# A change to a kernel

A Trainium2 kernel in raw Bass for eight cores. Each change is traced through the code before it is run; then its result is given, and at the end why.

## The inputs

From the reference program:

~~~python
D_MODEL = 2048
BATCH = 16
SEQ = 2048
DEPTH = 2
WIDTH_POOL = D_MODEL // 4
WIDTH_CONV = (3 * D_MODEL) // 8
WIDTH_SGU = D_MODEL - WIDTH_POOL - WIDTH_CONV
POOL_WINDOWS = (2, 4, 8, 16)
N_POOL_GROUPS = len(POOL_WINDOWS)
POOL_GROUP_DIM = WIDTH_POOL // N_POOL_GROUPS
CONV_WIDTH = 31
N_SGU_HEADS = 6
SGU_HEAD_DIM = WIDTH_SGU // N_SGU_HEADS
CHUNK = 128
D_FF = 4 * D_MODEL
IN_WIDTH = WIDTH_POOL + 2 * WIDTH_CONV + 2 * WIDTH_SGU
N_MOD = 6
LN_EPS = 1e-5
ALPHA = (2.0 * DEPTH) ** 0.25
BETA = (8.0 * DEPTH) ** -0.25
MOD_INIT = 0.5
kernel_name = 'hybrid_pool_conv_sgu_deepnorm_block'
def setup_inputs(seed: int = 0) -> dict:
    key = jax.random.key(seed)
    ks = jax.random.split(key, 24)
    f32 = jnp.float32
    nrm = lambda k, shape, s: jax.random.normal(k, shape, f32) * s
    L, D = DEPTH, D_MODEL
    return {
        'x': nrm(ks[0], (BATCH, SEQ, D), 1.0),
        'c': nrm(ks[1], (BATCH, D), 1.0),
        'w_mod': nrm(ks[2], (L, D, N_MOD * D), MOD_INIT * D ** -0.5),
        'b_mod': nrm(ks[3], (L, N_MOD * D), 0.02),
        'w_in': nrm(ks[4], (L, D, IN_WIDTH), D ** -0.5),
        'w_pool': nrm(ks[5], (L, N_POOL_GROUPS, POOL_GROUP_DIM, POOL_GROUP_DIM), POOL_GROUP_DIM ** -0.5),
        'ls_pool': 1.0 + nrm(ks[6], (L, WIDTH_POOL), 0.02),
        'conv_w': nrm(ks[7], (L, CONV_WIDTH, WIDTH_CONV), CONV_WIDTH ** -0.5),
        'conv_b': nrm(ks[8], (L, WIDTH_CONV), 0.02),
        'ln_conv_g': 1.0 + nrm(ks[9], (L, WIDTH_CONV), 0.02),
        'ln_conv_b': nrm(ks[10], (L, WIDTH_CONV), 0.02),
        'w_sgu': nrm(ks[11], (L, N_SGU_HEADS, CHUNK, CHUNK), CHUNK ** -0.5),
        'b_sgu': 1.0 + nrm(ks[12], (L, N_SGU_HEADS, CHUNK), 0.02),
        'ln_sgu_g': 1.0 + nrm(ks[13], (L, WIDTH_SGU), 0.02),
        'ln_sgu_b': nrm(ks[14], (L, WIDTH_SGU), 0.02),
        'w_out': nrm(ks[15], (L, D, D), BETA * D ** -0.5),
        'ln_mix_g': 1.0 + nrm(ks[16], (L, D), 0.02),
        'ln_mix_b': nrm(ks[17], (L, D), 0.02),
        'w_ff1': nrm(ks[18], (L, D, D_FF), D ** -0.5),
        'w_ff2': nrm(ks[19], (L, D_FF, D), BETA * D_FF ** -0.5),
        'ln_ff_g': 1.0 + nrm(ks[20], (L, D), 0.02),
        'ln_ff_b': nrm(ks[21], (L, D), 0.02),
    }
~~~

## The kernel

This version passes the check below. Parts that the changes do not touch are left out, as marked.

~~~python
import numpy as np
import concourse.bass as bass
import concourse.mybir as mybir
from concourse.bass_utils import run_bass_kernel_spmd
from contextlib import ExitStack
F32 = mybir.dt.float32
BF16 = mybir.dt.bfloat16
U8 = mybir.dt.uint8
I32 = mybir.dt.int32
AF = mybir.ActivationFunctionType
ALU = mybir.AluOpType
D = 2048
KC = 16
T = 512
L_ALL = 2
SEQ = 2048
UE = 4096
ZE = 4096
CE = 2560
KE = 2048
NCV = 12
PIECE = 2048
NPIECE = 8
ALPHA = (2.0 * L_ALL) ** 0.25
EPS = 1e-5
EPSM = EPS / (ALPHA * ALPHA)
NCORES = 8
NGC = 192
NMU = NGC // 2
U_A, U_GV, U_ZU, U_OUT, U_F1, U_F2 = 0, 2, 8, 11, 19, 51
NU = 83
NSU = 56
NPASS = 4
NHX = 4
COL = {1: 0, 2: 1, 5: 2, 6: 3, 7: 4, 3: 5, 4: 6}
PPN = (("lncg", 6), ("lncb", 6), ("lnsg", 6), ("lnsb", 6), ("ls", 4),
       ("lnmg", 16), ("lnmb", 16), ("lnfg", 16), ("lnfb", 16), ("cb", 48))
NPP = L_ALL * sum(n for _, n in PPN)
HALO = 4
HW = 64 + HALO
SHM, S1M, GMA, SHF, S1F, GFA = range(6)
NBANK = 6
SUMB, SQB = 6, 7
class Sem:
    def __init__(self, h):
        self.h, self.n = h, 0
class Events:
    def __init__(self, old):
        self.old, self.new = old, {}
    def up(self, sem, by, *names):
        sem.n += by
        for name in names:
            assert name not in self.new, name
            self.new[name] = (sem.h, sem.n)
        return sem.h, by
    def at(self, name):
        if self.old is None:
            return None
        return self.old[name]
class Engine:
    def __init__(self, e, ev):
        self.e, self.ev, self.seen = e, ev, {}
    def wait_ge(self, name):
        got = self.ev.at(name)
        if got is not None and self.seen.get(got[0].name, 0) < got[1]:
            self.e.wait_ge(got[0], got[1])
            self.seen[got[0].name] = got[1]
class Plan:
    def __init__(self, npair):
        self.npair = npair
        self.raw = []
        self.units = []
        self.begin, self.end = {}, {}
        self.rr = 0
        self.uses = [0] * NBANK
        self.turns = {}
        self.f = 0
        self.ln = 0
        self.held = {}
    def bank(self):
        i = self.rr % NBANK
        self.rr += 1
        self.uses[i] += 1
        return i, self.uses[i]
    def turn(self, buf, *names):
        was = self.turns.get(buf, ())
        self.turns[buf] = names
        return was
    def unit(self, kind, g, store=False):
        i = len(self.units)
        self.units.append((kind, g, store))
        self.begin.setdefault(len(self.raw), []).append(i)
        return i
    def done(self, i, *names):
        self.end.setdefault(len(self.raw), []).append((i, names))
    def add(self, *step):
        self.raw.append(step)
    def steps(self):
        out, live, last = [], {}, {}
        freed, fetched, stored = {}, {}, set()
        self.place = {}
        issued = 0
        def fill():
            nonlocal issued
            while issued < len(self.units):
                kind, g, keep = self.units[issued]
                size = 1 if kind == "s" else 4
                busy = {p for i in live for p in self.place[i]}
                spots = [p for p in range(0, NPIECE, size) if not busy & set(range(p, p + size))]
                if not spots:
                    return
                lo = min(spots, key=lambda p: max(last.get(p + d, -1) for d in range(size)))
                cnt = fetched.get((kind, g), 0)
                fetched[(kind, g)] = cnt + 1
                how, store = "load", False
                if kind in ("m", "f"):
                    how = "cast"
                elif kind in ("w", "z"):
                    late = kind == "z" or g % NU < U_F1
                    how = "cast" if cnt <= late else "load"
                    store = how == "cast" and cnt == late
                if store:
                    stored.add(issued)
                self.place[issued] = tuple(range(lo, lo + size))
                was = sorted({w for p in self.place[issued] for w in freed.get(p, ())}, key=str)
                out.append(("unit", issued, kind, g, lo, how, store, was))
                for p in self.place[issued]:
                    last[p] = issued
                live[issued] = True
                issued += 1
        for n, step in enumerate(self.raw):
            for i in self.begin.get(n, ()):
                fill()
                assert issued > i, (i, issued, step)
            out.append(step)
            for i, names in self.end.get(n, ()):
                live.pop(i)
                for p in self.place[i]:
                    freed[p] = tuple(names) + ((("stored", i),) if i in stored else ())
                fill()
        assert issued == len(self.units)
        return out
class Bg:
    def __init__(self, items, s0, s1):
        self.items, self.s0, self.s1, self.done = items, s0, s1, 0
    def pump(self, i):
        want = len(self.items) * (i + 1 - self.s0) / float(self.s1 - self.s0)
        while self.done < len(self.items) and self.done < want:
            self.items[self.done]()
            self.done += 1
    def flush(self):
        while self.done < len(self.items):
            self.items[self.done]()
            self.done += 1
def make_plan(npair):
    P = Plan(npair)
    NP_ = L_ALL * npair
    def mod(u):
        i = P.unit("m", u)
        P.done(i, ("mod_pe", u))
        P.add("mod", u, i, P.bank())
    def stat(n, sub, b, oc, pos):
        si = pos % 2
        sqt = (si, P.turn(("sq", si), ("acq", n, sub, b, pos))) if pos > 0 else None
        prev = P.first.get(b)
        if pos == 0:
            P.first[b] = oc
        P.add("stat", n, sub, b, oc, pos, prev, sqt)
    P.first = {}
    def stats():
        i = P.ln
        P.ln += 1
        return i, P.turn("stat", ("ln_last", i)), P.turn(("t", 0), ("recip", i))
    def main_ln(n, sub, b, extra):
        idx = []
        def begin():
            idx.append(stats())
        items = [lambda: None, lambda: (begin(), P.add("sa", n, sub, b, idx[0])),
                 lambda: P.add("sb", idx[0], float(D), 1), lambda: None, lambda: P.add("sc", idx[0][0])]
        for kc in range(KC):
            items.append(lambda kc=kc: P.add("norm", n, sub, b, kc, idx[0][0]))
            if extra[kc] is not None:
                items.append(extra[kc])
        return items
    def ln_mix(n, b):
        return main_ln(n, 0, b, [lambda kc=kc: P.add("h", n, 1, b, kc) for kc in range(KC)])
    def ln_ff(n, b):
        extra = [None] * KC
        for q in range(4):
            extra[q * 4 + 3] = lambda q=q: P.add("park", n, b, q)
        return main_ln(n, 1, b, extra)
    def hstream(n):
        def ld(i):
            P.add("hld", n, i, P.turn(("hx", i % NHX), ("h", n, 0, i // KC, i % KC)))
        def use(i):
            P.add("huse", n, i)
            if i + NHX < 2 * KC:
                ld(i + NHX)
        return [lambda: [ld(i) for i in range(NHX)]] + [lambda i=i: use(i) for i in range(2 * KC)]
    def plain_ff(n):
        return n % npair == 0
    def pair(n):
        l, p = n // npair, n % npair
        first = p == 0
        plain = plain_ff(n)
        ticks, att, bgs = [], {}, []
        def at(t, fn):
            att.setdefault(t, []).append(fn)
        def held(key, kind, g, begin):
            if begin:
                P.held[key] = P.unit(kind, g)
            return P.held[key]
        def gate(b, c):
            i = held("in", "w", l * NU + U_GV + c, b == 0)
            P.add("gate", n, b, c, i, P.bank(), P.turn(("ft", b), ("val", n, b, c)))
        def val(b, c):
            i = P.held["in"]
            if b == 1:
                P.done(i, ("val_pe", n, 1, c))
            P.add("val", n, b, c, i, P.bank(), P.turn(("hp", b), ("hs", n, b, c)))
        def cload(u):
            P.add("cload", n, u, "cast" if p < 2 else "load", p == 1)
        def conv(u):
            P.add("conv", n, u, P.bank(), P.turn(("co", u % 2), ("cs", n, u)))
            for v in (u + 1,) if u < 3 else (4, 5) if u == 3 else (u + 2,):
                if v < NCV:
                    cload(v)
        def csq(b, c):
            P.add("csq", n, b, c, P.turn(("hp", c % 2), ("cstat", n, b, c)))
        cln = {}
        def cstats(b, c):
            if c == 0:
                cln[b] = stats()
            P.add("cstat", n, b, c, cln[b])
        def conv_ln(b):
            def two(c):
                for k in (c, c + 1):
                    P.add("cnorm", n, b, k, cln[b][0], P.turn(("at", k % 2), ("silu", n, b, k)))
                for k in (c, c + 1):
                    P.add("silu", n, b, k)
            return [lambda: P.add("sb", cln[b], 768.0, 0), lambda: None, lambda: P.add("sc", cln[b][0])] + [
                lambda c=c: two(c) for c in range(0, 6, 2)]
        def pool(b, g):
            i = held("in", "w", l * NU + U_A + g // 2, g % 2 == 0 and b == 0)
            if g % 2 == 1 and b == 1:
                P.done(i, ("a_pe", n, b, g))
            P.add("a", n, b, g, i, P.bank(), P.turn(("at", b), ("pooled", n, b, g), ("ahalo", n, b, g)),
                  P.turn(("ft", 0), ("pooled", n, b, g)), P.turn(("ft", 1), ("pooled", n, b, g)))
        def zv(b, tb, i3):
            i = held("z", "z", l * 3 + i3, b == 0 and tb == 0)
            if b == 1 and tb == 3:
                P.done(i, ("zv_pe", n, b, tb, i3))
            P.add("zv", n, b, tb, i3, i, P.bank())
        def zu(b, h):
            i = held("in", "w", l * NU + U_ZU + h // 2, h % 2 == 0 and b == 0)
            if h % 2 == 1 and b == 1:
                P.done(i, ("zu_pe", n, b, h))
            P.add("zu", n, b, h, i, P.bank())
        def out(b, oc, begin, end):
            i = held("out", "w", l * NU + U_OUT + oc // 2, begin)
            if end:
                P.done(i, ("out_pe", n, b, oc))
            bank = P.bank()
            P.add("out", n, b, oc, i, bank)
            P.add("resid", n, 0, b, oc, bank, 0, True)
            stat(n, 0, b, oc, oc)
        def ff1(b, q, i, half, unit, names):
            j = half * 8 + i
            f = P.f % 2
            P.f += 1
            if names:
                P.done(unit, ("ff1_pe", n, q, b, j), *names[1:])
            P.add("ff1", n, q, b, j, half, unit, P.bank(), f, P.turn(("ft", f), ("f", n, q, b, j)))
        def ff2(b, q, i, half, unit, names):
            oc = half * 8 + i
            if names:
                P.done(unit, ("ff2_pe", n, q, b, oc), *names[1:])
            bank = P.bank()
            P.add("ff2", n, q, b, oc, half, unit, bank)
            P.add("resid", n, 1, b, oc, bank, q, q == NPASS - 1)
            if q == NPASS - 1:
                stat(n, 1, b, oc, 2 * i + half)
        def prep(su, unit):
            P.add("prep", l, su, unit, su % 2, P.turn(("st", su % 2), ("sstored", l, su)))
        def ff1_plain(q):
            def tick(i, b, half, begin, end):
                g = l * NU + U_F1 + q * 8 + i
                kind = "w" if q == 0 else "f"
                unit = held("ff", kind, g, begin)
                su = (q - 1) * 8 + i
                ff1(b, q, i, half, unit, end and ((0,) if q == 0 else (0, ("astored", l, su), ("prep", l, su))))
                if begin and q > 0:
                    prep(su, unit)
                if q == 0 and not plain and b == 1 and half == 1:
                    P.add("fcomb", n, q, i)
# ... lines 296 to 304 left out
        def ff2_plain(q):
            def tick(i, k):
                b, half = k % 2, k // 2
                g = l * NU + U_F2 + q * 8 + i
                su = 24 + q * 8 + i
                unit = held("ff", "f", g, k == 0)
                ff2(b, q, i, half, unit, (0, ("astored", l, su), ("prep", l, su)) if k == 3 else None)
                if k == 0:
                    prep(su, unit)
            for i in range(8):
                for k in range(4):
                    ticks.append(lambda i=i, k=k: tick(i, k))
        class Block:
            def __init__(self, typ, q, i):
                self.typ, self.q, self.i = typ, q, i
                self.su = (q - 1) * 8 + i if typ == 1 else 24 + q * 8 + i
                self.key = (n, typ, q, i)
# ... lines 322 to 353 left out
        def chain(blocks):
            order = []
            for k, blk in enumerate(blocks):
                order += [(blk, 2), (blk, 5)]
                if k:
                    order += [(blocks[k - 1], 7), (blocks[k - 1], 6)]
                order += [(blk, 1), (blk, 4), (blk, 3)]
            order += [(blocks[-1], 7), (blocks[-1], 6)]
            for blk, m in order:
                ticks.append(lambda blk=blk, m=m: blk.product(m))
# ... lines 364 to 370 left out
            at(4 * c + 10, lambda c=c: conv(2 * c + 1))
            for b in range(2):
                at(4 * c + 12, lambda b=b, c=c: P.add("ycload", n, b, c))
        at(4, lambda: cload(0))
        at(31, lambda: P.add("hgsave", n))
        for g in range(4):
            for b in range(2):
# ... lines 378 to 414 left out
        else:
# ... lines 416 to 418 left out
            bgs.append(Bg([lambda k=k: P.add("hcomb2", n, k) for k in range(8)], 132, 164))
            for q in range(NPASS):
                last = len(ticks)
                chain([Block(2, q, i) for i in range(8)]
                      + [Block(1, q + 1, i) for i in range(8) if q + 1 < NPASS])
        if n < NP_ - 1:
            bgs.append(Bg(hstream(n + 1), last + 1, len(ticks) - 2))
# ... lines 426 to 428 left out
        mods = lambda us: [lambda u=u: mod(u) for u in us]
# ... lines 430 to 432 left out
            bgs.append(Bg(mods(range(40, 48)), 108, 158))
        elif l == 0:
            a, z = 48 + 48 * (p - 1) // (npair - 1), 48 + 48 * p // (npair - 1)
            bgs.append(Bg(mods(range(a, z)), 4, 66))
        at(10, lambda: P.add("consts", l, n, P.bank(), P.bank()))
        P.add("constload", l, n)
        P.add("hghalo", n)
        for i, f in enumerate(ticks):
            f()
            for a in att.get(i, ()):
                a()
# ... lines 444 to 447 left out
            b_.flush()
        assert max(att) < len(ticks)
    P.nt = P.nr = 0
    P.add("setup")
    for b in range(2):
        for q in range(4):
            P.add("xload", 0, b, q)
# ... lines 455 to 466 left out
def build_program(npair):
    P = make_plan(npair)
    steps = P.steps()
    old = None
    for _ in range(2):
        nc, old = emit(npair, P, steps, old)
    return nc
def emit(npair, P, steps, old):
    nc = bass.Bass("TRN2", target_bir_lowering=False, dynamic_dma_scratch_size=4096)
    ntile = 2 * npair
    def dram(name, shape, dt, kind):
        return nc.dram_tensor(name, shape, dt, kind=kind).ap()
# ... lines 479 to 495 left out
    ev = Events(old)
    es = ExitStack()
    with es:
        def sem(name):
            return Sem(es.enter_context(nc.semaphore(name)))
        pe, act, dve, pool, sp = (Engine(e, ev) for e in (nc.tensor, nc.scalar, nc.vector, nc.gpsimd, nc.sync))
        pe_done, act_done, dve_done, pool_done = (sem(f"{x}_done") for x in ("pe", "act", "dve", "pool"))
        consts_in = [sem(f"consts_in{i}") for i in range(3)]
        unit_hw = [sem(f"unit_hw{i}") for i in range(NPIECE)]
        unit_sw = [sem(f"unit_sw{i}") for i in range(NPIECE)]
        stored = [sem(f"stored{i}") for i in range(NPIECE)]
        const_in = sem("const_in")
        conv_hw = [sem(f"conv_hw{i}") for i in range(2)]
        conv_sw = [sem(f"conv_sw{i}") for i in range(2)]
        conv_kept = [sem(f"conv_kept{i}") for i in range(2)]
        sum_out = [sem(f"sum_out{i}") for i in range(2)]
        a_out = [sem(f"a_out{i}") for i in range(2)]
        x_in = [sem(f"x_in{i}") for i in range(8)]
        hx_in = [sem(f"hx_in{i}") for i in range(NHX)]
        parked = [sem(f"parked{i}") for i in range(8)]
# ... lines 516 to 519 left out
        ARENA = 225088
        arena = es.enter_context(nc.sbuf_tensor("arena", [128, ARENA], U8))[:, :]
        psum = es.enter_context(nc.psum_tensor("ps", [128, 8 * 512], F32))[:, :]
        banks = [psum[:, i * 512:(i + 1) * 512] for i in range(8)]
        cur = [0]
        def alloc(nbytes):
            lo = (cur[0] + 63) // 64 * 64
            cur[0] = lo + nbytes
            assert cur[0] <= ARENA, cur[0]
            return lo
        def view(lo, dt, n):
            return arena[:, lo:lo + n * (4 if dt in (F32, I32) else 2)].bitcast(dt)
        XO = [alloc(32768) for _ in range(2)]
        HO = [alloc(16384) for _ in range(2)]
        HX0 = alloc(24576)
        F0 = alloc(57344)
# ... lines 536 to 538 left out
        YO = [alloc(16384) for _ in range(2)]
        HGO = [alloc(48 * HW * 2) for _ in range(2)]
        assert HGO[1] - HGO[0] == 48 * HW * 2
        VGO = [alloc(1024) for _ in range(2)]
        ATO = [alloc(528 * 4) for _ in range(2)]
        HPO = [alloc(1024) for _ in range(2)]
        COO = [alloc(1024) for _ in range(2)]
        assert cur[0] <= end_f
        cur[0] = end_f
        VLO = [HX0, HX0 + 6144]
        WKO = HX0 + 12288
        RG = alloc(NPIECE * PIECE)
        sq = [view(alloc(2048), F32, 512) for _ in range(2)]
        ACO = alloc(8192)
        acc = [view(ACO, F32, 512), view(ACO + 4096, F32, 512)]
        acq = [view(ACO + 2048, F32, 512), view(ACO + 6144, F32, 512)]
        rbuf = [view(ACO + 2048 * i, F32, 512) for i in range(4)]
        CVO = [ACO - 2048, ACO - 2048 + 5120]
        tb_ = [view(alloc(2048), F32, 512) for _ in range(2)]
        tmpa = tb_[0]
        ft = [view(alloc(528 * 4), F32, 528) for _ in range(2)]
# ... lines 560 to 583 left out
        fT = [view(F0 + b * 16384, BF16, KC * T).rearrange("p (k t) -> p k t", t=T) for b in range(2)]
        hX = [view(HX0 + m * 8192, BF16, 8 * T).rearrange("p (k t) -> p k t", t=T) for m in range(3)]
        fX = [view(FX0 + m * 8192, BF16, 8 * T).rearrange("p (k t) -> p k t", t=T) for m in range(3)]
        hx_in_buf = [view(HX0 + i * 2048, F32, T) for i in range(NHX)]
        cvw = [view(o, BF16, CE) for o in CVO]
        sums = [view(FX0 + i * 10240, BF16, 5120).rearrange("p (m t) -> p m t", t=1024) for i in range(2)]
        hg = view(HGO[0], BF16, 2 * 48 * HW).rearrange("p (b g t) -> p b g t", b=2, t=HW)
        vln = [view(o, BF16, 4 * 768).rearrange("p (b f) -> p b f", f=768) for o in VLO]
# ... lines 592 to 595 left out
        for nm, cnt in PPN:
            ppo[nm] = (o, cnt)
            o += L_ALL * cnt
        def ppv(nm, l, i0=0, cnt=1):
            o_, per = ppo[nm]
            return pp[:, o_ + l * per + i0:o_ + l * per + i0 + cnt]
        def dsc(m, l, kc, b):
            a = ((l * 6 + m) * 16 + kc) * 2 + b
            return der[:, a:a + 1]
        def mod_at(m, l, kc):
            return ("mod", l * 48 + m * 8 + kc // 2)
        def slot(i, dt, lo, cnt):
            return view(RG + P.place[i][0] * PIECE + lo, dt, cnt)
        def cbuf(u):
            return 0 if u < 4 else u % 2
        def ff1_last(n):
            return ("ff1_pe", n, NPASS - 1, 1, 15) if n % npair == 0 else ("prod", 6, n, 1, NPASS - 1, 7)
        def ff2_last(n):
            return ("ff2_pe", n, NPASS - 1, 1, 15) if n % npair == 0 else ("prod", 6, n, 2, NPASS - 1, 7)
        def operand(m, plain, extra, k):
            if m in (1, 6, 7):
                return extra[(1, 6, 7).index(m)][:, k, :]
            return plain[{2: 0, 5: 1, 4: 0, 3: 1}[m]][:, k + (8 if m in (5, 4) else 0), :]
        def cell(what, i):
            return {"11": (0, i), "12": (1, i), "21": (0, i + 8), "22": (1, i + 8)}[what]
        def vg(b, tb, i3):
            return view((YO[b] + 10240 + tb * 1024, HGO[b] + tb * 1024, VGO[b])[i3], F32, 256)
        def x_rows(n, b):
            return (b * npair + n % npair) * 128
        def pe_program():
            e = pe.e
            def take(bank):
                if bank[1] > 1:
                    pe.wait_ge(("free", bank[0], bank[1] - 1))
                return banks[bank[0]]
# ... lines 631 to 792 left out
        def act_program():
            e = act.e
            def h_op(n, sub, b, kc, src):
                l = n // npair
                msc, msh = ((S1M, SHM), (S1F, SHF))[sub]
                act.wait_ge(mod_at(msc, l, kc))
                act.wait_ge(mod_at(msh, l, kc))
                if sub == 1:
                    act.wait_ge(("zu_pe", n, b, 5))
                elif n > 0:
                    act.wait_ge(ff1_last(n - 1))
                names = [("h", n, sub, b, kc)]
                e.activation(out=hT[b][:, kc, :], in_=src, func=AF.Identity, scale=dsc(msc, l, kc, b),
                             bias=dsc(msh, l, kc, b)).then_inc(*ev.up(act_done, 1, *names))
            for s in steps:
# ... lines 808 to 900 left out
                elif k == "zfin":
                    _, n, b, tb = s
                    sm = small[b * 4 + tb]
                    act.wait_ge(("vshift", n, b, tb))
                    for i3 in range(3):
                        act.wait_ge(("zv", n, b, tb, i3))
                        names = [("zfin", n, b, tb)] if i3 == 2 else []
                        e.activation(out=vln[b][:, tb, i3 * 256:(i3 + 1) * 256], in_=vg(b, tb, i3), func=AF.Identity,
# ... lines 909 to 915 left out
                elif k == "stat":
                    _, n, sub, b, oc, pos, prev, sqt = s
                    act.wait_ge(("xf", n, sub, b, oc))
                    if pos == 0:
                        if n > 0 or sub > 0:
                            act.wait_ge(("sa", n, 0, b) if sub else ("sa", n - 1, 1, b))
                        e.activation(out=acq[b], in_=xT[b][:, oc, :], func=AF.Square).then_inc(
                            *ev.up(act_done, 1, ("sq", n, sub, b, 0)))
# ... lines 924 to 961 left out
        def dve_program():
            e = dve.e
            def ins(i, *names):
                i.then_inc(*ev.up(dve_done, 1, *names))
            for s in steps:
# ... lines 967 to 1103 left out
                elif k == "sgu":
# ... lines 1105 to 1117 left out
                    e.tensor_tensor(out=yT[b][:, 10 + h, :], in0=ft[b][:, 0:T], in1=yT[b][:, 10 + h, :],
                                    op=ALU.mult).then_inc(*ev.up(dve_done, 1, ("sgu", n, b, h)))
                elif k == "resid":
                    _, n, sub, b, oc, bank, q, final = s
# ... lines 1122 to 1135 left out
                        *ev.up(dve_done, 1, ("free", *bank), *names))
                elif k == "hcomb":
                    _, n, kk = s
                    for b in range(2):
                        dve.wait_ge(("h", n, 1, b, kk))
                        dve.wait_ge(("h", n, 1, b, kk + 8))
                    ins(e.tensor_tensor(out=hX[0][:, kk, :], in0=hT[0][:, kk, :], in1=hT[1][:, kk + 8, :], op=ALU.add))
# ... lines 1143 to 1239 left out
                elif k == "ff1":
# ... lines 1241 to 1243 left out
                    e.scalar_tensor_tensor(out=fT[b][:, j, :], in0=banks[bank[0]], scalar=0.0, in1=ft[f][:, 0:T],
                                           op0=ALU.is_gt, op1=ALU.mult).then_inc(
                        *ev.up(dve_done, 1, ("f", n, q, b, j), ("free", *bank)))
        def load(q, eng, s):
            _, i, kind, g, lo, how, store, was = s
            for w in was:
                q.wait_ge(w)
            if kind == "s":
                l, su, m = g
                rows = slice((l * NSU + su) * 128, (l * NSU + su + 1) * 128)
                q.wait_ge(("astored" if m in (3, 4) else "sstored", l, su))
                eng.dma_start(out=slot(i, BF16, 0, 1024),
                              in_=ws_d[rows, COL[m] * 1024:(COL[m] + 1) * 1024]).then_inc(
# ... lines 1257 to 1260 left out
            if how == "cast":
                eng.dma_start(out=slot(i, BF16, 0, UE), in_=f_d[rows, :], max_dma_last_dim=8192).then_inc(
                    *ev.up(unit_sw[lo], 16, ("unit", i)))
            else:
                q.wait_ge(("copy", kind, g))
                eng.dma_start(out=slot(i, BF16, 0, UE), in_=b_d[rows, :]).then_inc(
                    *ev.up(unit_hw[lo], 16, ("unit", i)))
        def conv_load(q, eng, n, u, how):
            l, i = n // npair, cbuf(u)
            if u in (0, 5) and n > 0:
                q.wait_ge(("sa", n - 1, 1, 0 if u == 0 else 1))
                q.wait_ge(("acq", n - 1, 1, 1, KC - 1))
            if u > 0 and u != 5:
                v = u - 1 if u < 5 else u - 2
                q.wait_ge(("conv_pe", n, v))
                if n % npair == 1:
                    q.wait_ge(("ckept", l, v))
            rows = slice((l * NCV + u) * 128, (l * NCV + u + 1) * 128)
            if how == "cast":
                eng.dma_start(out=cvw[i], in_=wcv_d[rows, :], max_dma_last_dim=8192).then_inc(
                    *ev.up(conv_sw[i], 16, ("cunit", n, u)))
            else:
                q.wait_ge(("ckept", l, u))
                eng.dma_start(out=cvw[i], in_=wcvb_d[rows, :]).then_inc(*ev.up(conv_hw[i], 16, ("cunit", n, u)))
        def pool_program():
            e = pool.e
            for s in steps:
# ... lines 1288 to 1295 left out
                elif k == "consts":
                    _, l, n, *two = s
                    w3 = wsm.rearrange("p (a t) -> p a t", t=128)
                    pool.wait_ge(("constload", n))
                    e.affine_select(out=w3, in_=w3, pattern=[[0, 6], [1, 128]], compare_op=ALU.is_ge, fill=0.0,
                                    base=0, channel_multiplier=-1).then_inc(*ev.up(pool_done, 1, ("wsm", n)))
                    pool.wait_ge(("wsm", n))
                    e.tensor_copy(out=wmt.rearrange("p a t -> p (a t)"), in_=wsm).then_inc(
                        *ev.up(pool_done, 1, ("wmt", n)))
                    e.tensor_copy(out=wpb.rearrange("p a t -> p (a t)"), in_=wpf).then_inc(
                        *ev.up(pool_done, 1, ("wpb", n)))
                elif k == "hghalo":
                    _, n = s
                    if n > 0:
                        pool.wait_ge(ff2_last(n - 1))
                        if (n - 1) % npair == 0:
                            pool.wait_ge(("sstored", (n - 1) // npair, NSU - 1))
                            pool.wait_ge(("sstored", (n - 1) // npair, NSU - 2))
                        if n % npair:
                            pool.wait_ge(("hgsave", n - 1))
                    for b in range(2):
                        if n % npair == 0:
# ... lines 1318 to 1321 left out
                elif k == "hgsave":
                    _, n = s
                    pool.wait_ge(("hghalo", n, 1))
                    for b in range(2):
                        for c in range(6):
                            pool.wait_ge(("hgload", n, b, c))
                        names = [("hgsave", n)] if b == 1 else []
                        e.tensor_copy(out=hhalo[:, b], in_=hg[:, b, :, HW - HALO:HW]).then_inc(
                            *ev.up(pool_done, 1, *names))
                elif k == "a":
                    _, n, b, g, i, bank, was, _, _ = s
                    for w in was:
                        pool.wait_ge(w)
                    if n % npair == 0:
                        m = e.memset(aT[b][:, 0:16], 0.0)
                    else:
                        pool.wait_ge(("ahalo", n - 1, b, g))
                        m = e.tensor_copy(out=aT[b][:, 0:16], in_=ahalo[:, b, g])
                    m.then_inc(*ev.up(pool_done, 1, ("athalo", n, b, g)))
# ... lines 1341 to 1367 left out
        def sp_program():
            e = sp.e
            for s in steps:
# ... lines 1371 to 1375 left out
                elif k == "unit":
# ... lines 1377 to 1379 left out
                    elif store:
                        b_d = {"w": wb_d, "z": wzb_d}[kind]
                        sp.wait_ge(("unit", i))
                        e.dma_start(out=b_d[g * 128:(g + 1) * 128, :], in_=slot(i, BF16, 0, UE)).then_inc(
                            *ev.up(stored[lo], 16, ("stored", i), ("copy", kind, g)))
                elif k == "cload":
# ... lines 1386 to 1388 left out
                    elif store:
                        r0 = (n // npair * NCV + u) * 128
                        sp.wait_ge(("cunit", n, u))
                        e.dma_start(out=wcvb_d[r0:r0 + 128, :], in_=cvw[cbuf(u)]).then_inc(
                            *ev.up(conv_kept[cbuf(u)], 16, ("ckept", n // npair, u)))
                elif k == "constload":
                    _, l, n = s
                    if n > 0:
                        sp.wait_ge(("h", n, 0, 1, KC - 1))
                    e.dma_start(out=view(WKO, F32, KE), in_=wk_d[l * 128:(l + 1) * 128, :]).then_inc(
                        *ev.up(const_in, 16, ("constload", n)))
                elif k == "prep":
                    _, l, su, i, st, was = s
                    r0 = (l * NSU + su) * 128
                    sp.wait_ge(("unit", i))
                    for m, at in ((3, 0), (4, 6144)):
                        names = [("astored", l, su)] if m == 4 else []
                        e.dma_start(out=ws_d[r0:r0 + 128, COL[m] * 1024:(COL[m] + 1) * 1024],
                                    in_=slot(i, BF16, at, 1024)).then_inc(*ev.up(a_out[st], 16, *names))
                    sp.wait_ge(("prep", l, su))
                    e.dma_start(out=ws_d[r0:r0 + 128, 0:5120], in_=sums[st].rearrange("p m t -> p (m t)")).then_inc(
                        *ev.up(sum_out[st], 16, ("sstored", l, su)))
                elif k == "xload":
                    _, n, b, q = s
                    r0 = x_rows(n, b)
                    if n > 0:
                        sp.wait_ge(("park", n - 1, b, q))
                    if n >= npair:
                        sp.wait_ge(("park", n - npair, b, q))
                    src = x_d if n < npair else xp_d
                    e.dma_start(out=view(XO[b] + q * 8192, F32, 2048),
                                in_=src[r0:r0 + 128, q * 2048:(q + 1) * 2048]).then_inc(
                        *ev.up(x_in[b * 4 + q], 16, ("xload", n, b, q)))
                elif k == "hld":
                    _, n, i, was = s
                    b, kc = i // KC, i % KC
                    r0 = x_rows(n, b)
                    sp.wait_ge(ff1_last(n - 1))
                    for w in was:
                        sp.wait_ge(w)
                    if n >= npair:
                        sp.wait_ge(("park", n - npair, b, kc // 4))
                    src = x_d if n < npair else xp_d
                    e.dma_start(out=hx_in_buf[i % NHX], in_=src[r0:r0 + 128, kc * T:(kc + 1) * T]).then_inc(
                        *ev.up(hx_in[i % NHX], 16, ("hld", n, i)))
                elif k == "val":
                    _, n, b, c, i, bank, _ = s
                    r0 = (b * 6 + c) * 128
                    sp.wait_ge(("val", n, b, c))
                    if n > 0:
                        sp.wait_ge(("hgload", n - 1, b, c))
                    e.dma_start(out=hs_d[r0:r0 + 128, :].rearrange("(p c) (g s) -> (c g) p s", p=8, g=8),
                                in_=hp[b].rearrange("q (p s) -> q p s", s=64)).then_inc(
                        *ev.up(hs_out[b], 16, ("hs", n, b, c)))
                elif k == "hgload":
                    _, n, b, c = s
                    r0 = (b * 6 + c) * 128
                    sp.wait_ge(("hs", n, b, c))
                    e.dma_start(out=hg[:, b, c * 8:c * 8 + 8, HALO:HW],
                                in_=hs_d[r0:r0 + 128, :].rearrange("q (g s) -> q g s", s=64)).then_inc(
                        *ev.up(hg_in[b * 6 + c], 16, ("hgload", n, b, c)))
                elif k == "conv":
                    _, n, u, bank, _ = s
                    c = u // 2
                    sp.wait_ge(("conv", n, u))
                    if n > 0:
                        sp.wait_ge(("ycload", n - 1, 0, c))
                        sp.wait_ge(("ycload", n - 1, 1, c))
                    e.dma_start(out=cs_d[c * 128:(c + 1) * 128, (u % 2) * 512:(u % 2 + 1) * 512],
# ... lines 1458 to 1472 left out
def _chunk_a(W, col):
    return W[:, col:col + 128].reshape(16, 128, 128).transpose(1, 0, 2).reshape(128, 2048)
# ... lines 1475 to 1516 left out
    def pch(a, n):
        return f(a).reshape(L_ALL, n, 128).transpose(2, 0, 1).reshape(128, -1)
# ... lines 1519 to 1523 left out
    wk = np.concatenate([np.concatenate([f(inp["w_sgu"])[l].transpose(2, 0, 1).reshape(128, 768),
                                         f(inp["w_pool"])[l].transpose(1, 0, 2).reshape(128, 512),
                                         np.broadcast_to(f(inp["b_sgu"])[l].reshape(1, 768), (128, 768))], axis=1)
                         for l in range(L_ALL)], axis=0)
    return dict(wsl=wsl, wz=wz, wcv=wcv, wk=np.ascontiguousarray(wk), wmod=wmod, bmod=bmod, pp=pp), cT
def _tile(x):
    B, S_, D_ = x.shape
    return np.ascontiguousarray(x.reshape(B, S_ // T, T, KC, 128).transpose(0, 1, 4, 3, 2).reshape(-1, KC * T))
def _untile(y, S_):
    return y.reshape(-1, S_ // T, 128, KC, T).transpose(0, 1, 4, 3, 2).reshape(-1, S_, D)
def _maps(inputs, ncores):
    x = np.asarray(inputs["x"], dtype=np.float32)
    sh, cT = _prep_shared(inputs)
    maps = []
    for r in range(ncores):
        m = dict(sh)
        m["x"] = _tile(x[2 * r:2 * r + 2])
        m["c2"] = np.ascontiguousarray(cT[:, :, 2 * r:2 * r + 2].reshape(128, 32))
        maps.append(m)
    return maps
def kernel(**inputs):
    B, S_, D_ = inputs["x"].shape
    maps = _maps(inputs, NCORES)
    nc = build_program(S_ // T)
    res = run_bass_kernel_spmd(nc, maps, core_ids=list(range(NCORES)))
    return np.concatenate([_untile(np.asarray(res.results[r]["y"], dtype=np.float32), S_)
                           for r in range(NCORES)], axis=0)
~~~

## The check

Each version is built for the chip and then run in the instruction-level simulator with its race detector on. The run must end, and the outputs must be finite and agree with the reference within bounds. A version can fail by a data race, a semaphore race, a deadlock, NaN or inf, wrong values, a read of memory that it has not written, or a refusal by the build. The simulator fills memory that was never written with NaN and refuses most reads of bytes that still belong to an earlier tile.

## Change 1, to the kernel above

~~~diff
--- before.py
+++ after.py
@@ -21,6 +21,7 @@
 NCV = 12
 PIECE = 2048
 NPIECE = 8
+SPARE = {"v": (8,), "c": (12,), "k": (16,), "f": (20, 24, 28, 32, 36, 40)}
 ALPHA = (2.0 * L_ALL) ** 0.25
 EPS = 1e-5
 EPSM = EPS / (ALPHA * ALPHA)
@@ -77,6 +78,13 @@
         self.f = 0
         self.ln = 0
         self.held = {}
+        self.windows, self.shut = [], {}
+    def lend(self, part, *names):
+        self.windows.append([part, len(self.raw), names, None, None])
+    def take_back(self, part, key):
+        w = [w for w in self.windows if w[0] == part][-1]
+        w[3:] = [len(self.raw), key]
+        self.shut.setdefault(key, [])
     def bank(self):
         i = self.rr % NBANK
         self.rr += 1
@@ -96,10 +104,12 @@
     def add(self, *step):
         self.raw.append(step)
     def steps(self):
-        out, live, last = [], {}, {}
-        freed, fetched, stored = {}, {}, set()
+        out, live, last, gone = [], {}, {}, {}
+        freed, fetched, stored, lent = {}, {}, set(), {}
         self.place = {}
         issued = 0
+        now = 0
+        end_at = {i: n for n, got in self.end.items() for i, _ in got}
         def fill():
             nonlocal issued
             while issued < len(self.units):
@@ -107,16 +117,30 @@
                 size = 1 if kind == "s" else 4
                 busy = {p for i in live for p in self.place[i]}
                 spots = [p for p in range(0, NPIECE, size) if not busy & set(range(p, p + size))]
+                home = {}
+                if size == 4:
+                    for w in self.windows:
+                        if w[1] <= now and end_at[issued] < w[3]:
+                            for p in SPARE[w[0]]:
+                                if p not in busy:
+                                    spots.append(p)
+                                    home[p] = w
                 if not spots:
                     return
                 lo = min(spots, key=lambda p: max(last.get(p + d, -1) for d in range(size)))
+                if lo in home:
+                    w = home[lo]
+                    if lent.get(lo) is not w:
+                        lent[lo] = w
+                        freed[lo] = w[2]
+                    self.shut[w[4]].append(issued)
                 cnt = fetched.get((kind, g), 0)
                 fetched[(kind, g)] = cnt + 1
                 how, store = "load", False
                 if kind in ("m", "f"):
                     how = "cast"
                 elif kind in ("w", "z"):
-                    late = kind == "z" or g % NU < U_F1
+                    late = (kind == "z" or g % NU < U_F1) and g < (3 if kind == "z" else NU)
                     how = "cast" if cnt <= late else "load"
                     store = how == "cast" and cnt == late
                 if store:
@@ -128,7 +152,11 @@
                     last[p] = issued
                 live[issued] = True
                 issued += 1
+        opens = {w[1] for w in self.windows}
         for n, step in enumerate(self.raw):
+            now = n
+            if n in opens:
+                fill()
             for i in self.begin.get(n, ()):
                 fill()
                 assert issued > i, (i, issued, step)
@@ -137,8 +165,10 @@
                 live.pop(i)
                 for p in self.place[i]:
                     freed[p] = tuple(names) + ((("stored", i),) if i in stored else ())
+                gone[i] = freed[self.place[i][0]]
                 fill()
         assert issued == len(self.units)
+        self.shut = {key: sorted({w for i in got for w in gone[i]}, key=str) for key, got in self.shut.items()}
         return out
 class Bg:
     def __init__(self, items, s0, s1):
@@ -219,12 +249,12 @@
                 P.done(i, ("val_pe", n, 1, c))
             P.add("val", n, b, c, i, P.bank(), P.turn(("hp", b), ("hs", n, b, c)))
         def cload(u):
-            P.add("cload", n, u, "cast" if p < 2 else "load", p == 1)
+            keep = 1 if l == 0 else 0
+            P.add("cload", n, u, "cast" if p <= keep else "load", p == keep)
         def conv(u):
             P.add("conv", n, u, P.bank(), P.turn(("co", u % 2), ("cs", n, u)))
-            for v in (u + 1,) if u < 3 else (4, 5) if u == 3 else (u + 2,):
-                if v < NCV:
-                    cload(v)
+            if u + 2 < NCV:
+                cload(u + 2)
         def csq(b, c):
             P.add("csq", n, b, c, P.turn(("hp", c % 2), ("cstat", n, b, c)))
         cln = {}
@@ -371,7 +401,8 @@
             at(4 * c + 10, lambda c=c: conv(2 * c + 1))
             for b in range(2):
                 at(4 * c + 12, lambda b=b, c=c: P.add("ycload", n, b, c))
-        at(4, lambda: cload(0))
+        at(2, lambda: P.take_back("c", ("cv0", n)) if n % npair == 1 else None)
+        at(2, lambda: [cload(0), cload(1)])
         at(31, lambda: P.add("hgsave", n))
         for g in range(4):
             for b in range(2):
@@ -419,6 +450,7 @@
             bgs.append(Bg([lambda k=k: P.add("hcomb2", n, k) for k in range(8)], 132, 164))
             for q in range(NPASS):
                 last = len(ticks)
+                ff1_end = ("prod", 6, n, 1, NPASS - 1, 7)
                 chain([Block(2, q, i) for i in range(8)]
                       + [Block(1, q + 1, i) for i in range(8) if q + 1 < NPASS])
         if n < NP_ - 1:
@@ -433,10 +465,23 @@
             bgs.append(Bg(mods(range(40, 48)), 108, 158))
         elif l == 0:
             a, z = 48 + 48 * (p - 1) // (npair - 1), 48 + 48 * p // (npair - 1)
-            bgs.append(Bg(mods(range(a, z)), 4, 66))
+            bgs.append(Bg(mods(range(a, a + 8)), 2, 36))
+            bgs.append(Bg(mods(range(a + 8, z)), 70, 112))
         at(10, lambda: P.add("consts", l, n, P.bank(), P.bank()))
+        if n == 0:
+            P.take_back("c", ("cv0", 0))
+            P.take_back("k", ("wk", 0))
+            P.take_back("f", ("hg", 0))
         P.add("constload", l, n)
         P.add("hghalo", n)
+        at(45, lambda: P.take_back("v", ("vln", n)))
+        at(69, lambda: [P.lend(part, ("sgu", n, 0, 5), ("sgu", n, 1, 5)) for part in "vck"])
+        if not plain:
+            at(115, lambda: [P.take_back(part, ("hx", n)) for part in "vck"])
+            if n < NP_ - 1:
+                at(last, lambda: P.lend("v", ff1_end))
+        else:
+            at(last, lambda: P.take_back("k", ("hst", n + 1)))
         for i, f in enumerate(ticks):
             f()
             for a in att.get(i, ()):
@@ -448,6 +493,8 @@
             b_.flush()
         assert max(att) < len(ticks)
     P.nt = P.nr = 0
+    for part in "vckf":
+        P.lend(part)
     P.add("setup")
     for b in range(2):
         for q in range(4):
@@ -501,15 +548,16 @@
         pe, act, dve, pool, sp = (Engine(e, ev) for e in (nc.tensor, nc.scalar, nc.vector, nc.gpsimd, nc.sync))
         pe_done, act_done, dve_done, pool_done = (sem(f"{x}_done") for x in ("pe", "act", "dve", "pool"))
         consts_in = [sem(f"consts_in{i}") for i in range(3)]
-        unit_hw = [sem(f"unit_hw{i}") for i in range(NPIECE)]
-        unit_sw = [sem(f"unit_sw{i}") for i in range(NPIECE)]
-        stored = [sem(f"stored{i}") for i in range(NPIECE)]
+        spare = [p for part in SPARE.values() for p in part]
+        unit_hw = {i: sem(f"unit_hw{i}") for i in [*range(NPIECE), *spare]}
+        unit_sw = {i: sem(f"unit_sw{i}") for i in [0, 4, *spare]}
+        stored = {i: sem(f"stored{i}") for i in [0, 4, *spare]}
         const_in = sem("const_in")
         conv_hw = [sem(f"conv_hw{i}") for i in range(2)]
         conv_sw = [sem(f"conv_sw{i}") for i in range(2)]
         conv_kept = [sem(f"conv_kept{i}") for i in range(2)]
         sum_out = [sem(f"sum_out{i}") for i in range(2)]
-        a_out = [sem(f"a_out{i}") for i in range(2)]
+        a_out = [sem(f"a_out{i}") for i in range(8)]
         x_in = [sem(f"x_in{i}") for i in range(8)]
         hx_in = [sem(f"hx_in{i}") for i in range(NHX)]
         parked = [sem(f"parked{i}") for i in range(8)]
@@ -546,14 +594,14 @@
         assert cur[0] <= end_f
         cur[0] = end_f
         VLO = [HX0, HX0 + 6144]
-        WKO = HX0 + 12288
+        WKO = HX0 + 13312
         RG = alloc(NPIECE * PIECE)
         sq = [view(alloc(2048), F32, 512) for _ in range(2)]
         ACO = alloc(8192)
         acc = [view(ACO, F32, 512), view(ACO + 4096, F32, 512)]
         acq = [view(ACO + 2048, F32, 512), view(ACO + 6144, F32, 512)]
         rbuf = [view(ACO + 2048 * i, F32, 512) for i in range(4)]
-        CVO = [ACO - 2048, ACO - 2048 + 5120]
+        CVO = [HX0 + 8192, ACO - 2048]
         tb_ = [view(alloc(2048), F32, 512) for _ in range(2)]
         tmpa = tb_[0]
         ft = [view(alloc(528 * 4), F32, 528) for _ in range(2)]
@@ -584,7 +632,7 @@
         fT = [view(F0 + b * 16384, BF16, KC * T).rearrange("p (k t) -> p k t", t=T) for b in range(2)]
         hX = [view(HX0 + m * 8192, BF16, 8 * T).rearrange("p (k t) -> p k t", t=T) for m in range(3)]
         fX = [view(FX0 + m * 8192, BF16, 8 * T).rearrange("p (k t) -> p k t", t=T) for m in range(3)]
-        hx_in_buf = [view(HX0 + i * 2048, F32, T) for i in range(NHX)]
+        hx_in_buf = [view(HX0 + 16384 + i * 2048, F32, T) for i in range(NHX)]
         cvw = [view(o, BF16, CE) for o in CVO]
         sums = [view(FX0 + i * 10240, BF16, 5120).rearrange("p (m t) -> p m t", t=1024) for i in range(2)]
         hg = view(HGO[0], BF16, 2 * 48 * HW).rearrange("p (b g t) -> p b g t", b=2, t=HW)
@@ -604,10 +652,12 @@
             return der[:, a:a + 1]
         def mod_at(m, l, kc):
             return ("mod", l * 48 + m * 8 + kc // 2)
+        def home(p):
+            return RG + p * PIECE if p < NPIECE else HX0 + (p - 8) * PIECE if p < 20 else F0 + (p - 20) * PIECE
         def slot(i, dt, lo, cnt):
-            return view(RG + P.place[i][0] * PIECE + lo, dt, cnt)
+            return view(home(P.place[i][0]) + lo, dt, cnt)
         def cbuf(u):
-            return 0 if u < 4 else u % 2
+            return u % 2
         def ff1_last(n):
             return ("ff1_pe", n, NPASS - 1, 1, 15) if n % npair == 0 else ("prod", 6, n, 1, NPASS - 1, 7)
         def ff2_last(n):
@@ -902,6 +952,11 @@
                     _, n, b, tb = s
                     sm = small[b * 4 + tb]
                     act.wait_ge(("vshift", n, b, tb))
+                    act.wait_ge(("conv_pe", n, NCV - 2))
+                    for w in P.shut[("vln", n)]:
+                        act.wait_ge(w)
+                    if n in (1, npair):
+                        act.wait_ge(("ckept", n // npair, NCV - 2))
                     for i3 in range(3):
                         act.wait_ge(("zv", n, b, tb, i3))
                         names = [("zfin", n, b, tb)] if i3 == 2 else []
@@ -1136,6 +1191,8 @@
                         *ev.up(dve_done, 1, ("free", *bank), *names))
                 elif k == "hcomb":
                     _, n, kk = s
+                    for w in P.shut[("hx", n)]:
+                        dve.wait_ge(w)
                     for b in range(2):
                         dve.wait_ge(("h", n, 1, b, kk))
                         dve.wait_ge(("h", n, 1, b, kk + 8))
@@ -1267,13 +1324,18 @@
                     *ev.up(unit_hw[lo], 16, ("unit", i)))
         def conv_load(q, eng, n, u, how):
             l, i = n // npair, cbuf(u)
-            if u in (0, 5) and n > 0:
-                q.wait_ge(("sa", n - 1, 1, 0 if u == 0 else 1))
+            if u == 0:
+                if n > 0:
+                    q.wait_ge(ff1_last(n - 1))
+                for w in P.shut.get(("cv0", n), ()):
+                    q.wait_ge(w)
+            if u == 1 and n > 0:
+                q.wait_ge(("sa", n - 1, 1, 0))
                 q.wait_ge(("acq", n - 1, 1, 1, KC - 1))
-            if u > 0 and u != 5:
-                v = u - 1 if u < 5 else u - 2
+            if u > 1:
+                v = u - 2
                 q.wait_ge(("conv_pe", n, v))
-                if n % npair == 1:
+                if n in (1, npair):
                     q.wait_ge(("ckept", l, v))
             rows = slice((l * NCV + u) * 128, (l * NCV + u + 1) * 128)
             if how == "cast":
@@ -1306,6 +1368,8 @@
                         *ev.up(pool_done, 1, ("wpb", n)))
                 elif k == "hghalo":
                     _, n = s
+                    for w in P.shut.get(("hg", n), ()):
+                        pool.wait_ge(w)
                     if n > 0:
                         pool.wait_ge(ff2_last(n - 1))
                         if (n - 1) % npair == 0:
@@ -1395,6 +1459,9 @@
                     _, l, n = s
                     if n > 0:
                         sp.wait_ge(("h", n, 0, 1, KC - 1))
+                    else:
+                        for w in P.shut[("wk", 0)] + P.shut[("cv0", 0)]:
+                            sp.wait_ge(w)
                     e.dma_start(out=view(WKO, F32, KE), in_=wk_d[l * 128:(l + 1) * 128, :]).then_inc(
                         *ev.up(const_in, 16, ("constload", n)))
                 elif k == "prep":
@@ -1404,7 +1471,7 @@
                     for m, at in ((3, 0), (4, 6144)):
                         names = [("astored", l, su)] if m == 4 else []
                         e.dma_start(out=ws_d[r0:r0 + 128, COL[m] * 1024:(COL[m] + 1) * 1024],
-                                    in_=slot(i, BF16, at, 1024)).then_inc(*ev.up(a_out[st], 16, *names))
+                                    in_=slot(i, BF16, at, 1024)).then_inc(*ev.up(a_out[su % 8], 16, *names))
                     sp.wait_ge(("prep", l, su))
                     e.dma_start(out=ws_d[r0:r0 + 128, 0:5120], in_=sums[st].rearrange("p m t -> p (m t)")).then_inc(
                         *ev.up(sum_out[st], 16, ("sstored", l, su)))
@@ -1424,6 +1491,8 @@
                     b, kc = i // KC, i % KC
                     r0 = x_rows(n, b)
                     sp.wait_ge(ff1_last(n - 1))
+                    for w in P.shut.get(("hst", n), ()):
+                        sp.wait_ge(w)
                     for w in was:
                         sp.wait_ge(w)
                     if n >= npair:
~~~

### Trace

1. Hunks in order.
 - `SPARE` adds pieces 8 (v), 12 (c), 16 (k) and 20 to 40 (f).
 - `lend`/`take_back` record windows with raw step indices; `self.shut` collects release names per key.
 - `steps` offers spare spots to size-4 units, and `late` now applies only below the first layer.
 - `cload`/`conv` become a two-buffer alternation, with `keep` 1 or 0 by layer.
 - Ticks 2, 45, 69, 115 and `last` open and close windows; the mods are split into two spans.
 - Unit semaphores become dicts, and `a_out` grows to 8.
 - `WKO` moves to HX0+13312, `CVO` to `[HX0 + 8192, ACO - 2048]`, and `hx_in_buf` to HX0+16384.
 - `home(p)` maps pieces, and `cbuf` is `u % 2`.
 - Waits are added to zfin, hcomb, conv_load, hghalo, constload (n = 0 only) and hld.

2. Byte map inside HX0 (24576 bytes). v is 0 to 8192, c is 8192 to 16384, k is 16384 to 24576. vln is 0 to 12288, and cvw[0] is 8192 to 13312. The constants are 13312 to 21504 (`KE` 2048 fp32 is 8192 bytes). hx_in_buf is 16384 to 24576. So the constants overlap the last 3072 bytes of slot c and the first 5120 bytes of slot k. The f slots cover F0 to F0+49152, inside the 57344 bytes there.

3. Do the dict keys suffice? Casts and stores happen only for size-4 units, whose `lo` is 0, 4 or a spare; the dicts hold `[0, 4, *spare]`. Kind "s" is loaded into 0 to 7 through `unit_hw`, which has those keys. The printed net growth is 21 semaphores (39 unit/stored against 24, and `a_out` 8 against 2); the Trainium skill gives 256 per NeuronCore, and the printed families leave room.

4. Is any window left with `w[3]` None, which would break `end_at[issued] < w[3]`? With npair 4: at n = 0, c, k and f close before constload, and v closes at 45. The tick-69 windows of a plain pair close as k at `last`, c at tick 2 of n+1 (n+1 is 1 or 5, both 1 mod 4), and v at 45 of n+1. Non-plain pairs close all three at 115, and the later v closes at 45 of the next pair. n = 7 lends none at the end. All close.

5. cvw[0] against vln[1] (6144 to 12288). zfin waits `("conv_pe", n, NCV - 2)`, the last even u, and at n = 1 and 4 the store `ckept`. Those are the storing pairs: `p == keep` gives p = 1 for layer 0 and p = 0 for layer 1. Closed.

6. conv_load: u = 0 waits `ff1_last(n - 1)`, which covers the PE reads of hX[1], plus `shut[("cv0", n)]`. u = 1 keeps the `sa` and `acq` waits for the bytes around ACO. From u = 2 the buffer's last reader is u-2. Closed.

7. The f window at n = 0: hghalo waits on its mods. The zv and val outputs follow PE work issued after those mods, and matmuls complete in program order. `setup`'s own buffers are in left-out lines.

8. v and hx: v is lent at `last` with `ff1_end`, product 6 of the last type-1 block, which chain order puts last, so reads of hX[0] are over. hcomb waits `("hx", n)`. hld waits `ff1_last(n-1)` and, after a plain pair, `("hst", n)`, which covers slot k before hx_in_buf lands there.

9. The moved constants are written by constload on SP. At n = 0 it waits on `P.shut[("wk", 0)] + P.shut[("cv0", 0)]`, both slots that it overlaps. For n > 0 it waits only `("h", n, 0, 1, KC - 1)`. Does that cover slot c at n = 1?

10. Slot c is lent in pair 0 after tick 69 and taken back by `at(2, lambda: P.take_back("c", ("cv0", n)) ...)` at tick 2 of pair 1. `P.add("constload", l, n)` of pair 1 is added before its tick 0. So every unit ending by the close of pair 0 satisfies `end_at[issued] < w[3]` and may sit in slot c, while `cv0` is consumed only by conv_load(0), later. For p = 1 that is a cast.

11. Which units use slot c last? The final plain second-product pass has 8 units of 4 ticks. k is withdrawn around `last`, so the spots are 0, 4, 8 and 12, and `lo = min(spots, key=...last...)` rotates them. Slot 12 therefore holds one of the last few units, roughly i = 4 to 7. Units of pair 1 end after tick 2, so they cannot replace it; its final occupant is a second-product unit of pair 0.

12. What reads that occupant's bytes from HX0+13312? The slot starts at HX0+8192, so these are slot bytes 5120 to 8192. `prep` issues `in_=slot(i, BF16, at, 1024)` with at = 6144: a DMA reading slot bytes 6144 to 8192, HX0+14336 to 16384, signalled as `("astored", l, su)`. constload writes exactly those bytes. PE also reads the slot in the unit's four ticks.

13. Does the h event imply `astored`? The h chain is hld, then ACT. hld waits ff1_last(0), the hst units (slot k), the earlier users of hx and, only from n >= npair, park. ACT order adds stat squares, which follow resid and ff2 up to about the third-last tick. None waits `astored` for slot c's occupant. SP itself waits `("unit", i)` and `("prep", l, su)` after issuing the a_out DMAs, but not their completion. The later wait on the `st` buffer is for `sstored`, a different DMA.

14. Could another wait cover it? Pair 1's first units are casts and stores (layer 0, cnt 1), and SP waits `("unit", i)` before the store. Those casts waited on `freed` of their own slots 0, 4 or 8, whose names concern other su values, on other a_out semaphores (`su % 8`). Slot 12 gets no successor before constload. The names in `shut[("cv0", 1)]` are waited for only ahead of conv_load(0). The left-out parts of sp_program and pool_program could hold a wait, but the constload branch is printed whole.

15. Does one queue order the two DMAs? Both leave SP, but the Trainium skill's DMA page states that completion order is not given by the issuing engine or queue, and that only the completion semaphore orders dependent transfers. At descriptor level it also says that when a later descriptor completes, an earlier one on the same SDMA engine's queue has finished reading. That bounds one engine's ring; the overwrite still has no semaphore behind it. If the occupant is i = 7, the unordered PE reads are worse: hstream ends at `len(ticks) - 2`, so the last h follows about tick len-3 while ticks len-2 and len-1 still read the unit.

16. The same shape recurs at n = 5 after plain pair 4. For n = 2 to 4 and 6 to 7, c was taken back at 115 and hcomb waited on it, so the fault is confined to the pairs after plain ones.

17. `a_out` by `su % 8`: su and su+8 share a semaphore, and the rotation reuses a slot within about five units, waiting `astored` of the old one, so su has landed before su+8 issues. No finding.

18. Weighing: only step 10's gap survives. It is structural: slot c's tail is overwritten by constload at n = 1 with no wait for its last occupant's store or, depending on the rotation, its matmuls. A race detector should meet it at the end of pair 0, before any wrong value is compared. The residual doubt is a left-out wait or leniency between DMAs of one queue. The forecast is a data race.

Verdict before the run: it fails with a data race (chance of passing: 13 in 100).

### Result

The version failed with a data race.

~~~text
RaceCondition: Single-core race (core 0)
WRITE(arena) without proper synchronization with prior op READ(arena) which is PE instruction #31843, but this WRITE is only synchronized with PE instructions through #31822. The current op is SDMA packets on HWDGE queue of SP (qSPDynamicHW) engines 0,1,2,3,4,5,6,7,8,9,10,11,12,13,14,15 (#2211 on engine 0).
Prior Instruction I-36262 :  PE Matmult out=[dt.float32@ps_set+2560:[[4096, 128], [1, 512]]] in=[dt.bfloat16@arena_set+71680:[[112544, 128], [1, 512]], dt.bfloat16@arena_set+55808:[[112544, 128], [1, 128]]] start_tensor_calc=False stop_tensor_calc=False tile_size=(128, 128) tile_position=(0, 0) 
Current Instruction I-90008 :  SP DMACopy out=[dt.float32@arena_set+27904:[[56272, 128], [1, 2048]]] in=[dt.float32@wk_set+262144:[[2048, 128], [1, 2048]]] queue=qSPDynamicHW mode=Copy oob_is_err=True cce_op=AluOpType.bypass single_packet=False ant_dge_precooked=True  update:S[const_in]+=16
~~~

## Trying a fix

Steps 15 and 16: `wk_set+262144` is layer 1, so pair 5; byte 111616 is `WKO`; PE #31843 is a plain `ff2` matmul, half 1, b 1, in slot c. `constload` must wait for `("cv0", n)`; closing slot c before it keeps those names in the past.

~~~diff
--- before.py
+++ after.py
@@ -402,5 +402,4 @@
             for b in range(2):
                 at(4 * c + 12, lambda b=b, c=c: P.add("ycload", n, b, c))
-        at(2, lambda: P.take_back("c", ("cv0", n)) if n % npair == 1 else None)
         at(2, lambda: [cload(0), cload(1)])
         at(31, lambda: P.add("hgsave", n))
@@ -473,4 +472,6 @@
             P.take_back("k", ("wk", 0))
             P.take_back("f", ("hg", 0))
+        if n % npair == 1:
+            P.take_back("c", ("cv0", n))
         P.add("constload", l, n)
         P.add("hghalo", n)
@@ -1460,6 +1461,6 @@
                     if n > 0:
                         sp.wait_ge(("h", n, 0, 1, KC - 1))
-                    else:
-                        for w in P.shut[("wk", 0)] + P.shut[("cv0", 0)]:
+                    for key in (("wk", n), ("cv0", n)):
+                        for w in P.shut.get(key, ()):
                             sp.wait_ge(w)
                     e.dma_start(out=view(WKO, F32, KE), in_=wk_d[l * 128:(l + 1) * 128, :]).then_inc(
~~~

SP now waits for the last matmul, `prep` and `astored` of every unit in slot c before the constants land, at pairs 1 and 5. The window closes before `constload`, so no awaited event comes after that step in the plan and no cycle is expected. No semaphore or byte is added. The remaining risk is a second race in pair 5 or later, or in left-out lines, that the first message hid. Chance of passing: 77 in 100.

The patched version passed the check.

The run confirms that both edits together pass the check; neither was tested alone, and the patched version was not run on a chip. The patch cures the fault: at pairs 1 and 5 the write waits for the slot's last users. The try's "the last matmul, `prep` and `astored` of every unit" is too wide: the names are those given to `P.done`, with `("stored", i)` added for a unit that is stored, and a unit of the first `ff1` pass, for one, has no `prep` or `astored` among them. It gives up the overlap of `constload`, and of the SP DMAs queued behind it, with those users, and closes slot c slightly earlier. "half 1" rests on left-out PE lines, so it is likely only.

## Why change 1 failed

The rule that decides the case is that a DMA overwriting bytes must be ordered after the compute instructions that read them earlier, by a wait on them or on an event that implies their end, or by an explicit drain. It comes from the race message, and the Trainium skill's overview calls unsynchronised access to the same memory a real hazard, so a chip is exposed too; corruption there was not run. Before the change weight units stayed in RG, outside the bytes of the constants, so the h event sufficed.

The trace in hindsight. Steps 9, 10 and 15 decided it. Step 15's PE branch is what was reported, and the gap of 21 instructions fits two unordered 16-matmul ticks, likely i = 7. Step 18 is false in "should meet it at the end of pair 0": the reported place is n = 5, which step 16 named. Why n = 1 was not the reported pair is not shown. Step 12's `astored` pair was not the one reported. Step 1 misstates `late`: `g < NU` keeps it for layer 0 alone. Step 10's "For p = 1 that is a cast" holds at n = 1 only; at n = 5 `keep` is 0 and `cload` is a load. Step 13 misorders SP: it waits `("unit", i)` before the a_out DMAs and only `("prep", l, su)` after them. Steps 7, 14 and 17 rested partly on left-out lines or an assumed rotation; the patched version's pass keeps the `a_out` change of step 17, but settles that for the simulator only.

To carry over. When a buffer region is lent out as weight slots and another operand is moved to overlap it, check that the loan closes before the operand's write is issued, and that this write is ordered after the last borrower's reads, by a wait of its own or through an event that implies them. A wait ahead of a later write to the same slot does not help.
